# A change to a kernel

A Trainium2 kernel in Tile. Each change is traced through the code before it is run; then its result is given, and at the end why.

## The inputs

From the reference program:

~~~python
D_MODEL = 1024
BATCH = 1
SEQ = 1024
DEPTH = 1
SSM_GROUP = 16
SSM_GROUPS = D_MODEL // 32
SSM_WIDTH = SSM_GROUP * SSM_GROUPS
SSM_STATE = 64
DT_MIN = 1e-3
DT_MAX = 1e-1
FOX_HEAD_DIM = 64
FOX_HEADS = D_MODEL // 128
FOX_WIDTH = FOX_HEADS * FOX_HEAD_DIM
Q_BLOCK = 128
MEM_LEN = 256
MEM_HEADS = 4
MEM_HEAD_DIM = 128
MEM_WIDTH = MEM_HEADS * MEM_HEAD_DIM
FFN_HIDDEN = -(-8 * D_MODEL // (3 * 256)) * 256
N_BRANCHES = 2
RMS_EPS = 1e-6
SPLIT_Q = SSM_WIDTH
SPLIT_K = SPLIT_Q + FOX_WIDTH
SPLIT_V = SPLIT_K + FOX_WIDTH
SPLIT_F = SPLIT_V + FOX_WIDTH
SPLIT_G = SPLIT_F + FOX_HEADS
IN_WIDTH = SPLIT_G + N_BRANCHES * D_MODEL
kernel_name = "hybrid_s5_fox_gated_block"
~~~

The reference program's inputs, by name, type and shape:

~~~text
x: float32 [1, 1024, 1024]
mem: float32 [1, 256, 1024]
norm_mix: float32 [1, 1024]
w_in: float32 [1, 1024, 4104]
b_forget: float32 [1, 8]
lam_re: float32 [1, 32, 64]
lam_im: float32 [1, 32, 64]
log_dt: float32 [1, 32]
b_re: float32 [1, 32, 64, 16]
b_im: float32 [1, 32, 64, 16]
c_re: float32 [1, 32, 16, 64]
c_im: float32 [1, 32, 16, 64]
d_skip: float32 [1, 512]
w_glu: float32 [1, 512, 2048]
w_fox_o: float32 [1, 512, 1024]
w_mix_out: float32 [1, 1024, 1024]
norm_mem_q: float32 [1, 1024]
norm_mem_kv: float32 [1, 1024]
w_mem_q: float32 [1, 1024, 512]
w_mem_kv: float32 [1, 1024, 1024]
w_mem_o: float32 [1, 512, 1024]
norm_ffn: float32 [1, 1024]
w_ffn_in: float32 [1, 1024, 5632]
w_ffn_out: float32 [1, 2816, 1024]
norm_final: float32 [1024]
~~~

## The kernel

This version passes the check below. Parts that the changes do not touch are left out, as marked.

~~~python
from collections import namedtuple
from contextlib import ExitStack
import concourse.bass as bass
import concourse.tile as tile
from concourse import mybir
from concourse.masks import make_identity
from concourse._compat import with_exitstack
F32 = mybir.dt.float32
F32R = mybir.dt.float32r
I32 = mybir.dt.int32
BF16 = mybir.dt.bfloat16
AF = mybir.ActivationFunctionType
# ... lines 13 to 16 left out
P = 128
D = 1024
L = 1024
# ... lines 20 to 22 left out
DH = 64
ML = 256
MH = 4
FH = 2816
EPS = 1e-6
SLOT = 1040
WSLOT = 1088
# ... lines 30 to 38 stand in the diff
Fm Fn G D0 D1 D2 F0 F1 D3 F2 F3 X24 Qm Qn R-1 Tm0 Tm1 Tm2 Tm3 Em0 Em1 W0 Em2 Em3 X6 W1 K0 D4 W2 K1 Q0 M D5 W3 j0 Q1 R0 k0 F4 K2 Q2 j1 W4 k1 S0v K3 F5 Q3 R1 j2 S1v W5 k2 V0 D6 j3 S2v k3 V1 S3v F6 | F7 D7 L T00 E00 T01 E01 T02 E02 T03 E03 W6 Q4 Q5 R2
T04 E04 T05 E05 V2 D8 T06 E06 T07 E07 W7 V3 S4v S5v W8 v D9 U00 Q6 Q7 R3 S6v S7v W9 Da u00
T10 E10 T11 E11 U10 Wa T12 E12 T13 E13 Db u10 T14 E14 U20 Wb T15 E15 T16 E16 T17 E17 u20 U30 P0 u30 P1 U01 P2 u01 U11 u11 P3 U21 P4 u21 U31 P5 u31
"""
EXTRA = (5, 8, 8, 10, 11, 11, 14, 15, 15, 17, 18, 18, 21, 22, 22, 24, 24, 25, 25, 28, 29, 29, 31)
MAGIC = 12582912.0
RSQRT_BITS = 1597463007.0
# ... lines 46 to 52 left out
MULT = [*range(1, 9), *range(0, 128, 8), *range(0, 1024, 128)]
# ... lines 54 to 62 left out
class Act:
    def __init__(self, pool, tag, bufs, nk, n, kg=2, name="a", lazy=False):
        self.kg, self.width = kg, D // kg
        def mk(s, k, h):
            return pool.tile([P, D], F32R, tag=tag, bufs=bufs, name=f"{name}{s}{k}_{h}") \
                .rearrange("p (k c) -> p k c", k=kg)
        def half(h):
            for k in range(nk // kg):
                for s, t in (("h", self.hi), ("l", self.lo)):
                    t[k][h] = mk(s, k, h)
        n_h = n // self.width
        self.hi, self.lo = [[[None] * n_h for _ in range(nk // kg)] for _ in range(2)]
        self.half = half
# ... lines 76 to 87 left out
def weave(main, side, lead=0):
    n, m, done = len(main) - lead, len(side), 0
    for i, f in enumerate(main):
# ... lines 91 to 95 left out
class Shared:
    def __init__(self, pool):
        self.pool = pool
    def tmp(self, name, dt=F32):
        return self.pool.tile([P, D], dt, tag="tmp", bufs=6, name=name)
    def half(self, name, dt=F32):
        return self.pool.tile([P, 512], dt, tag="half", bufs=8, name=name)
class Block:
    BANKS = {"mm": 3, "sc": 2, "pv": 2, "misc": 1}
    def __init__(self, ctx, tc):
        self.tc, self.nc = tc, tc.nc
        nc = self.nc
        self.V, self.A, self.G, self.T, self.S = nc.vector, nc.scalar, nc.gpsimd, nc.tensor, nc.sync
        self.const = ctx.enter_context(tc.tile_pool(name="const", bufs=1))
        self.small = ctx.enter_context(tc.tile_pool(name="small", bufs=3))
        self.wpool = ctx.enter_context(tc.tile_pool(name="wpool", bufs=4))
        self.dram = ctx.enter_context(tc.tile_pool(name="dram", bufs=1, space=DRAM))
# ... lines 113 to 119 left out
    def bank(self, tag=None):
        if tag is None:
            self.nbank = (self.nbank + 1) % 5
            tag = ("mm", "sc", "mm", "sc", "mm")[self.nbank]
        return self.psum.tile([P, 512], F32, tag=tag, bufs=self.BANKS[tag], name=tag)
    def wload(self, src, pool_lo=False):
        cols = src.shape[-1]
        raw = self.wpool.tile([P, SLOT], F32, tag="raw", bufs=2, name="raw")
        self.S.dma_start(raw[:, :cols], src)
        hi = self.wpool.tile([P, WSLOT], F32R, tag="whi", name="whi")
        lo = self.wpool.tile([P, WSLOT], F32R, tag="wlo", name="wlo")
        self.split(hi[:, :cols], lo[:, :cols], raw[:, :cols], pool_lo)
        return hi, lo
    def wblock(self, src, nk, pool_lo=False):
        n = src.shape[-1]
        return tuple(t[:, :n].rearrange("p (k c) -> p k c", k=nk) for t in self.wload(src, pool_lo))
    def mm3(self, ps, lh, ll, rh, rl, first, last):
        T = self.T
        T.matmul(ps, lh, rh, start=first, stop=False)
        T.matmul(ps, lh, rl, start=False, stop=False)
        T.matmul(ps, ll, rh, start=False, stop=last)
    def gemm_t(self, ps, wh, wl, act, h, nk, k0=0):
        for k in range(nk):
            rh, rl = act.rhs(k, h)
            self.mm3(ps, wh[:, k0 + k, :], wl[:, k0 + k, :], rh, rl, k == 0, k == nk - 1)
    def split(self, hi, lo, src, pool_lo=False):
        self.A.copy(hi, src)
        (self.G if pool_lo else self.V).tensor_sub(lo, src, f32(hi))
    def rstd(self, src):
        ss = self.small.tile([P, 2], F32, name="ss")
        for i in range(2):
            self.A.activation(self.junk, src[:, 512 * i:512 * i + 512], AF.Square, scale=1.0 / 32, accum_out=ss[:, i:i + 1])
        return self.rsqrt(ss, parts=2)
    def rsqrt(self, ms, parts=1):
        G, n = self.G, ms.shape[-1] // parts
# ... lines 155 to 159 left out
        G.tensor_tensor(out=r, in0=v, in1=self.mhalf[:, 0:n], op=ALU.pow)
        G.tensor_tensor(out=t, in0=r, in1=r, op=ALU.mult)
        G.tensor_tensor(out=t, in0=t, in1=v, op=ALU.mult)
        G.tensor_scalar(out=t, in0=t, scalar1=-0.5, scalar2=1.5, op0=ALU.mult, op1=ALU.add)
        G.tensor_tensor(out=r, in0=t, in1=r, op=ALU.mult)
        return r
    def rsqrt_dve(self, a, b):
        V = self.V
        v, m, ri = [self.small.tile([P, 1], dt, name=s) for s, dt in (("fv", F32), ("fm", F32), ("fr", I32))]
        r = f32(ri)
        V.tensor_scalar(out=v, in0=a, scalar1=b, scalar2=None, op0=ALU.add)
        V.tensor_scalar(out=ri, in0=v.bitcast(I32), scalar1=-0.5, scalar2=RSQRT_BITS, op0=ALU.mult, op1=ALU.add)
        V.tensor_scalar(out=m, in0=v, scalar1=-0.5, scalar2=None, op0=ALU.mult)
        for _ in range(3):
# ... lines 174 to 176 left out
    def bcast_gain(self, pool, g):
        gb = pool.tile([P, D], F32, tag="gbc", bufs=1, name="gbc")
        self.S.dma_start(gb, g.partition_broadcast(P))
        return gb
    def norm_scale(self, xs, src, r, gb, pool=False):
# ... lines 182 to 187 left out
        ps = self.bank(bank)
# ... lines 189 to 199 left out
        ps = self.bank("misc")
        one = self.ident.bitcast(BF16)
        for _ in range(n):
            self.T.matmul(ps[:, :2 * P], one[:, :P], one, start=True, stop=True)
    def exp_parts(self, tile_, X):
        V = self.V
        xc, k, r, p = [tile_(s) for s in ("xc", "k", "r", "p")]
        V.tensor_scalar(out=xc, in0=X, scalar1=-87.0, scalar2=88.0, op0=ALU.max, op1=ALU.min)
        V.tensor_scalar(out=k, in0=xc, scalar1=INV_LN2, scalar2=MAGIC, op0=ALU.mult, op1=ALU.add)
        V.tensor_scalar(out=k, in0=k, scalar1=-MAGIC, scalar2=None, op0=ALU.add)
        V.scalar_tensor_tensor(out=r, in0=k, scalar=-LN2_HI, in1=xc, op0=ALU.mult, op1=ALU.add)
        V.scalar_tensor_tensor(out=r, in0=k, scalar=-LN2_LO, in1=r, op0=ALU.mult, op1=ALU.add)
        V.tensor_scalar(out=p, in0=r, scalar1=EXP_C[0], scalar2=None, op0=ALU.mult)
# ... lines 213 to 215 left out
        V.tensor_scalar(out=ib, in0=k, scalar1=127.0, scalar2=8388608.0, op0=ALU.add, op1=ALU.mult)
        return p, f32(ib)
    def sincos(self, pool, tmp_pool, X, n, tag):
        V = self.V
# ... lines 220 to 222 left out
        V.tensor_scalar(out=k, in0=X, scalar1=INV_2PI, scalar2=MAGIC, op0=ALU.mult, op1=ALU.add)
        V.tensor_scalar(out=k, in0=k, scalar1=-MAGIC, scalar2=None, op0=ALU.add)
        V.scalar_tensor_tensor(out=h, in0=k, scalar=-TWO_PI_1, in1=X, op0=ALU.mult, op1=ALU.add)
        V.scalar_tensor_tensor(out=h, in0=k, scalar=-TWO_PI_2, in1=h, op0=ALU.mult, op1=ALU.add)
        V.scalar_tensor_tensor(out=h, in0=k, scalar=-TWO_PI_3, in1=h, op0=ALU.mult, op1=ALU.add)
        V.tensor_scalar(out=h, in0=h, scalar1=0.5, scalar2=None, op0=ALU.mult)
        V.tensor_mul(h2, h, h)
        V.tensor_scalar(out=s, in0=h2, scalar1=SIN_C[0], scalar2=None, op0=ALU.mult)
        for a in SIN_C[1:]:
            V.scalar_tensor_tensor(out=s, in0=s, scalar=a, in1=h2, op0=ALU.add, op1=ALU.mult)
        V.scalar_tensor_tensor(out=s, in0=s, scalar=1.0, in1=h, op0=ALU.add, op1=ALU.mult)
        V.tensor_scalar(out=c, in0=h2, scalar1=COS_C[0], scalar2=None, op0=ALU.mult)
        for a in COS_C[1:]:
            V.scalar_tensor_tensor(out=c, in0=c, scalar=a, in1=h2, op0=ALU.add, op1=ALU.mult)
        sn, cs = tl("sn"), tl("cs")
        V.scalar_tensor_tensor(out=sn, in0=c, scalar=1.0, in1=s, op0=ALU.add, op1=ALU.mult)
        V.tensor_scalar(out=sn, in0=sn, scalar1=2.0, scalar2=None, op0=ALU.mult)
        V.tensor_mul(cs, s, s)
        V.tensor_scalar(out=cs, in0=cs, scalar1=-2.0, scalar2=1.0, op0=ALU.mult, op1=ALU.add)
        return sn, cs, s
@with_exitstack
def hybrid_block_kernel(ctx: ExitStack, tc: tile.TileContext, x, mem, norm_in, w_u, w_qk, w_v, w_gate, b_forget,
                        ssm_par, w_glu, w_fox_o, w_mix_out, norm_mem_q, w_mem_q, w_mem_kv, w_mem_o,
                        norm_ffn, w_ffn_in, w_ffn_out, norm_final, out):
    B = Block(ctx, tc)
    nc, V, A, G, T, S = B.nc, B.V, B.A, B.G, B.T, B.S
# ... lines 249 to 255 left out
    gate_d = B.dram.tile([2 * D, L], F32, name="gate_d")
# ... lines 257 to 262 left out
    big = ctx.enter_context(tc.tile_pool(name="big", bufs=16))
    uT = Act(big, "big", 16, 8, L, name="u")
    with tc.tile_pool(name="ssm", bufs=1) as sp:
        s5 = S5(B, sp, ssm_par)
        with tc.tile_pool(name="xin", bufs=1) as xp:
            stage_in(B, xp, s5, x, mem, norm_in, w_u, w_mem_kv, uT, u_d, kv_d)
        with tc.tile_pool(name="qp", bufs=1, reuse_waits="tile") as qp:
            stage_ssm(B, s5, qp, uT, w_gate, gate_d, u_d, y_d, yo_d, w_ffn_in, f_d)
    sh = Shared(ctx.enter_context(tc.tile_pool(name="sh", bufs=1, reuse_waits="tile")))
    glu = Glu(B, sh, big, yo_d, w_glu, gate_d)
    with tc.tile_pool(name="fox", bufs=1, reuse_waits="tile") as fp:
        Fox(B, fp, sh, uT, w_qk, w_v, b_forget[0], cum_d, rd_d, att_d).run(
            glu, mix_sums(B, sh, w_mix_out, ms_d))
    with tc.tile_pool(name="st2", bufs=1, reuse_waits="tile") as s2:
        stage_tail(B, big, s2, sh, xt, glu, att_d, gate_d, kv_d, w_fox_o, w_mix_out, ms_d, f_d, norm_mem_q, w_mem_q,
                   w_mem_o, norm_ffn[0], w_ffn_in, w_ffn_out, norm_final, out)
def stage_in(B, xp, s5, x, mem, norm_in, w_u, w_mem_kv, uT, u_d, kv_d):
    V, A, T, S, small = B.V, B.A, B.T, B.S, B.small
    junk = xp.tile([P, D], BF16, name="junk")
    mT = Act(xp, "mT", 4, 8, ML, kg=4, name="m")
    tiles, ss, rs, raw, w, ps, us, kv = {}, {}, {}, {}, {}, {}, [], []
    names = {"m": -2, "n": -1, **{str(t): t for t in range(NT)}}
    gain = xp.tile([P, 16], F32, name="gain")
    def fetch(t):
        tiles[t] = xp.tile([P, D], F32, tag="xt", bufs=8, name="xt")
        S.dma_start(tiles[t], mem[(t + 2) * P:(t + 3) * P, :] if t < 0 else x[t * P:(t + 1) * P, :])
# ... lines 289 to 299 left out
    def scale(t, on):
# ... lines 301 to 328 left out
    def wget(i):
        raw[i] = xp.tile([P, D], F32, tag="raw", bufs=2, name="rawx") if i % 4 > 1 else \
            B.wpool.tile([P, SLOT], F32, tag="raw", bufs=2, name="raw")[:, :D]
        S.dma_start(raw[i], w_mem_kv[i] if i < 8 else w_u[i - 8])
    def wsplit(i, pool):
        hl = [B.wpool.tile([P, WSLOT], F32R, tag=t_, name=t_)[:, :D] for t_ in ("whi", "wlo")]
# ... lines 335 to 348 left out
    def keys_out(h):
        if not kv:
            kv.extend(xp.tile([P, D], F32R, tag="kv", bufs=4, name="kv") for _ in range(4))
        cs = slice(h * ML, (h + 1) * ML)
# ... lines 353 to 372 left out
    def ssm_in(q, h):
        ps["u", q, h] = B.bank("mm")
        B.gemm_t(ps["u", q, h], *w[8 + q], uT, h, 8)
    def ssm_out(q, h):
# ... lines 377 to 379 left out
        A.copy(uv[:, :, 64 * h:64 * h + 64], ps.pop(("u", q, h)).rearrange("p (c t) -> p t c", t=8))
# ... lines 381 to 383 left out
    half = lambda a: (-1 if a[0] == "m" else int(a[0]), int(a[1]))
    acts = {"F": lambda a: fetch(names[a]), "G": lambda a: S.dma_start(gain, norm_in), "Q": lambda a: square(names[a]),
            "R": lambda a: root(int(a)), "M": lambda a: spread(), "S": lambda a: scale(names[a[0]], a[1:]),
            "T": lambda a: turn(*half(a)), "E": lambda a: evac(*half(a)),
# ... lines 388 to 390 left out
            "u": lambda a: ssm_out(int(a[0]), int(a[1])), "L": lambda a: s5.load(),
            "P": lambda a: next(prep, None), "X": lambda a: B.warm(int(a))}
    def take(steps):
        for step in steps.split():
            acts[step[0]](step[1:])
    first, rest = ORDER_IN.split("|")
    A.activation(junk[:, 0:2], B.mhalf, AF.Square)
    with B.tc.manual_schedule():
        take(first)
    B.tc.no_sync_barrier()
    take(rest)
def ffn_operands(B, pool, w_ffn_in, f_d, j):
    V, S = B.V, B.S
    r = {}
    def fetch():
        for i in range(2):
            r[i] = pool.tile([P, D], F32, name=f"fr{i}")
            S.dma_start(r[i], w_ffn_in[j, i])
    def put(n, src):
        st = pool.tile([P, D], F32R, tag="fst", bufs=2, name="fst")
        B.split(st[:, :512], st[:, 512:], src)
# ... lines 412 to 417 left out
    return [fetch] + [lambda n=n: step(n) for n in (1, 2, 3, 5, 6, 4, 7)]
def y_operands(B, pool, y_d, yo_d, p):
    V, S = B.V, B.S
    r = {}
    def fetch():
        for h in range(2):
            r[h] = pool.tile([P, D], F32, name=f"fr{h}")
            for q in range(2):
                S.dma_start(r[h][:, 512 * q:512 * q + 512].rearrange("p (t c) -> p t c", t=4),
                            y_d[2 * p + q, 4 * h:4 * h + 4].rearrange("t m g c -> (m g) t c"))
    def put(n, src):
        st = pool.tile([P, D], F32R, tag="fst", bufs=2, name="fst")
        B.split(st[:, :512], st[:, 512:], src)
# ... lines 431 to 443 left out
    return [fetch] + [lambda n=n: step(n) for n in (1, 2, 5, 7, 6, 3)]
def stage_ssm(B, s5, qp, uT, w_gate, gate_d, u_d, y_d, yo_d, w_ffn_in, f_d):
    A, S = B.A, B.S
    s5.qp = qp
    w, gs = {}, {}
    def gate(j, h):
        if h == 0:
            w[j] = B.wblock(w_gate[j], 8)
        ps = B.bank()
        B.gemm_t(ps, *w[j], uT, h, 8)
        if h == 0:
            gs[j] = qp.tile([P, D], F32, tag="gs", bufs=2, name="gs")
        done = A.activation(by_step(gs[j], h), columns_of(ps), AF.Sigmoid).ins
        if h == 1:
            A.dma_start(gate_d[j * P:(j + 1) * P, :], gs.pop(j))
        return done
    gates = [lambda j=j, h=h: gate(j, h) for j in range(16) for h in range(2)]
    s5.weights(0)
    todo = {}
    for q in range(4):
        todo[4 + 7 * q] = [lambda q=q: s5.turn_weights(q)]
        todo[5 + 7 * q] = [lambda q=q: s5.states(q, u_d)] + ([lambda q=q: s5.weights(q + 1)] if q < 3 else [])
        todo[9 + 7 * q] = [lambda q=q: s5.out(q), lambda q=q: s5.store(q, y_d)]
# ... lines 467 to 469 left out
    for i, f in enumerate(gates):
        for g in todo.get(i, []):
            g()
        if i in EXTRA:
            with B.tc.issue_after(done):
                for _ in range(EXTRA.count(i)):
                    extra.pop(0)()
# ... lines 477 to 479 left out
def mix_sums(B, sh, w_mix_out, ms_d):
    w = {}
    def fetch(p):
        w[p] = sh.tmp("wm1"), sh.tmp("wm2")
        for i in range(2):
            B.S.dma_start(w[p][i], w_mix_out[2 * p + i])
    def sums(p, part):
        w1, w2 = w[p]
        b11, b12, b21, b22 = w1[:, :512], w1[:, 512:], w2[:, :512], w2[:, 512:]
        for n, o, i in ((5, b11, b12), (7, b12, b22), (6, b22, b11), (4, b21, b22))[2 * part:2 * part + 2]:
            B.V.tensor_add(o, o, i)
            B.S.dma_start(ms_d[n, p // 2][:, 512 * (p % 2):512 * (p % 2) + 512], o)
    return [[lambda p=p: fetch(p) for p in range(4)], [lambda p=p, i=i: sums(p, i) for p in range(4) for i in range(2)]]
def stage_tail(B, big, s2, sh, x, glu, att_d, gate_d, kv_d, w_fox_o, w_mix_out, ms_d, f_d, g_cols, w_mem_q, w_mem_o, g_ffn,
               w_ffn_in, w_ffn_out, g_fin, out):
    nc, V, A, G, T, S, small, ident = B.nc, B.V, B.A, B.G, B.T, B.S, B.small, B.ident
    NS2 = 16
    def bslot(dt=F32, name="b"):
        return big.tile([P, D], dt, tag="big", name=name)
    def slot(dt=F32, name="t"):
        return s2.tile([P, D], dt, tag="t", bufs=NS2, name=name)
    tmp = sh.tmp
    def load(src, name):
        t_ = sh.half(name)
        S.dma_start(t_, src)
# ... lines 505 to 534 stand in the diff
        def op(n):
            src = {1: a11, 2: a12, 5: a21, 6: a11, 3: a12, 4: a22}.get(n)
            if n == 7:
                src = sh.half("m7")
                V.tensor_sub(src, a11, a21)
            elif n == 5:
                V.tensor_sub(a21, a22, a21)
            elif n == 6:
                V.scalar_tensor_tensor(out=a11, in0=a21, scalar=-1.0, in1=a11, op0=ALU.mult, op1=ALU.subtract)
            elif n == 3:
                V.scalar_tensor_tensor(out=a12, in0=a11, scalar=-1.0, in1=a12, op0=ALU.mult, op1=ALU.subtract)
            late = p == 1 or p == 2 and n not in (3, 4)
            t_ = (bslot if late else slot)(F32R, "mo")
            ops[n, p] = t_[:, :512], t_[:, 512:]
            B.split(*ops[n, p], src)
        return [(i, p, lambda n=n: op(n)) for i, n in enumerate((1, 2, 7, 5, 6, 3, 4))]
    def drain(n):
# ... lines 552 to 591 stand in the diff
    msets = [[B.bank(t_) for t_ in tags] for tags in (("mm", "mm", "mm", "sc"), ("misc", "pv", "pv", "sc"))]
    wm = {}
    def residual(t):
        H[t] = bslot(name=f"h{t}")
        S.dma_start(H[t], x[t])
    def mix_weights(n):
        for q in range(2):
            raw = B.wpool.tile([P, SLOT], F32, tag="raw", bufs=2, name="raw")[:, :D]
            if n > 3:
                S.dma_start(raw, ms_d[n, q])
            else:
                for i in range(2):
                    S.dma_start(raw[:, 512 * i:512 * i + 512],
                                w_mix_out[2 * (2 * q + i) + (n > 1)][:, 512 * (n > 2):512 * (n > 2) + 512])
            hl = [B.wpool.tile([P, WSLOT], F32R, tag=t_, name=t_)[:, :D] for t_ in ("whi", "wlo")]
            B.split(*hl, raw)
            for i in range(2):
                wm[n, 2 * q + i] = [t_[:, 512 * i:512 * i + 512] for t_ in hl]
    def mix(n, p, i):
        hi, lo = ops[n, p]
        wh, wl = wm[n, p]
        ps = msets[n in (2, 7, 4)][i]
        gi = slice(i * P, (i + 1) * P)
        for k, (l_, r_) in enumerate(((hi, wh), (hi, wl), (lo, wh))):
# ... lines 616 to 621 left out
        V.tensor_tensor(out=h, in0=h, in1=msets[n in (2, 7, 4)][i], op=op)
# ... lines 623 to 625 left out
    def norm_rows(t):
        xs = xss[t] = bslot(name="xs")
        V.tensor_scalar(out=xs, in0=H[t], scalar1=B.rstd(H[t]), scalar2=None, op0=ALU.mult)
    def norm_cols(half, k):
        ps = B.bank(("misc", "pv", "pv")[k % 3])
        for i in range(4):
            T.transpose(ps[:, i * P:(i + 1) * P], xss[4 * half + i][:, k * P:(k + 1) * P], ident)
        g = gcol[:, k:k + 1]
        hi, lo = u2.rhs(k, half)
        A.activation(hi, ps, AF.Copy, scale=g)
        V.scalar_tensor_tensor(out=lo, in0=ps, scalar=g, in1=f32(hi), op0=ALU.mult, op1=ALU.subtract)
    mix_weights(1)
    drain(2)
# ... lines 639 to 641 left out
    for m, n in enumerate(MORDER[:5]):
        for p in range(4):
            for i in range(4):
                mix(n, p, i)
            drain(3)
# ... lines 647 to 652 left out
    u2.half(0)
    steps = [(n, i) for n in (4, 3) for i in range(4)]
    for m, (n, i) in enumerate(steps):
# ... lines 656 to 663 left out
        if m % 4 == 3:
            wq += [B.wblock(w_mem_q[h], 8) for h in range(len(wq), len(wq) + 2)]
    u2.half(1)
    qT = Act(big, "big", 16, 4, L, name="mq")
    def mem_q(h, hf):
        ps = B.bank()
        B.gemm_t(ps, *wq[h], u2, hf, 8)
        B.split(*qT.rhs(h, hf), ps)
# ... lines 672 to 679 left out
    kth, ktl, vh, vl = [slot(F32R, "kv") for _ in range(4)]
    gf = B.bcast_gain(s2, g_ffn)
    sc = float(DH * 2) ** -0.5
    pts, oT, pes = {}, {}, {}
    def mem_scores(hf, b, tt):
        t = 4 * hf + tt
        pe = sh.half("pe")
        mx = small.tile([P, 2], F32, name="mx")
        sm = small.tile([P, 2], F32, name="sm")
        ps = B.bank("mm")
# ... lines 690 to 694 left out
        V.tensor_reduce(out=mx, in_=ps.rearrange("p (h k) -> p h k", h=2), axis=AX.X, op=ALU.max)
        V.tensor_scalar(out=mx, in0=mx, scalar1=-sc, scalar2=None, op0=ALU.mult)
        for i in range(2):
            A.activation(pe[:, i * ML:(i + 1) * ML], ps[:, i * ML:(i + 1) * ML], AF.Exp, bias=mx[:, i:i + 1],
                         scale=sc, accum_out=sm[:, i:i + 1])
        V.reciprocal(sm, sm)
        pev = pe.rearrange("p (h k) -> p h k", h=2)
        G.tensor_tensor(out=pev, in0=pev, in1=sm.unsqueeze(2).to_broadcast([P, 2, ML]), op=ALU.mult)
        pes[hf, b, tt] = pe
    def mem_turn(hf, b, tt):
        pe = pes.pop((hf, b, tt))
        if tt == 0:
            pts[b] = [(tmp("pth", F32R), tmp("ptl", F32R)) for _ in range(2)]
        pt = B.bank("misc")
        for i in range(4):
            T.transpose(pt[:, i * P:(i + 1) * P], pe[:, i * P:(i + 1) * P], ident)
        for i in range(2):
            hi, lo = [p_.rearrange("p (k c) -> p k c", k=2)[:, :, tt * P:(tt + 1) * P] for p_ in pts[b][i]]
            B.split(hi, lo, pt[:, 2 * i * P:2 * (i + 1) * P].rearrange("p (k c) -> p k c", k=2))
    def mem_values(hf, b):
        if b == 0:
            oT[hf] = [[(bslot if hf else slot)(F32R, n) for _ in range(2)] for n in ("oh", "ol")]
        oh, ol = oT[hf]
        for i in range(2):
            ps = B.bank("pv")
            for kt in range(2):
                cs = slice(kt * 512 + (2 * b + i) * P, kt * 512 + (2 * b + i + 1) * P)
                ks = slice(512 * kt, 512 * kt + 512)
                B.mm3(ps, vh[:, cs], vl[:, cs], pts[b][i][0][:, ks], pts[b][i][1][:, ks], kt == 0, kt == 1)
            B.split(oh[b][:, i * 512:(i + 1) * 512], ol[b][:, i * 512:(i + 1) * 512], ps)
# ... lines 725 to 734 left out
    steps = [(hf, b, tt) for hf in range(2) for b in range(2) for tt in range(4)]
# ... lines 736 to 771 left out
        ps = [B.turn(xs, b, ("misc", "pv")[b]) for b in range(2)]
# ... lines 773 to 786 left out
        V.scalar_tensor_tensor(out=a12, in0=a11, scalar=-1.0, in1=a12, op0=ALU.mult, op1=ALU.subtract)
# ... lines 788 to 797 left out
    raws, wts, ev = {}, {}, {}
    def w_fetch(j):
        raws[j] = B.wpool.tile([P, SLOT], F32, tag="raw", bufs=2, name="raw")[:, :D], tmp("rawb")
# ... lines 801 to 807 left out
    def ring(tag):
        return lambda dt, name: B.wpool.tile([P, WSLOT], dt, tag=tag, name=tag)[:, :D]
    def wpair():
        return [B.wpool.tile([P, WSLOT], F32R, tag=t_, name=t_)[:, :D] for t_ in ("whi", "wlo")]
# ... lines 812 to 862 left out
        V.scalar_tensor_tensor(out=c1, in0=c1, scalar=-1.0, in1=b3, op0=ALU.mult, op1=ALU.subtract)
# ... lines 864 to 867 left out
        V.scalar_tensor_tensor(out=g[:, :512], in0=b1, scalar=-1.0, in1=a0, op0=ALU.mult, op1=ALU.mult)
# ... lines 869 to 879 left out
    def gated(p):
        ge, go = gs.pop(2 * p), gs.pop(2 * p + 1)
        a11, a21, a12, a22 = ge[:, :512], ge[:, 512:], go[:, :512], go[:, 512:]
        s24, s3 = slot(name="s24"), sh.half("s3")
        for n, a_ in ((1, a11), (2, a12), (4, a22)):
            S.dma_start(c_d[n, p], a_)
        V.tensor_sub(s3, a11, a21)
        V.tensor_sub(a21, a22, a21)
        V.scalar_tensor_tensor(out=s24[:, :512], in0=a21, scalar=-1.0, in1=a11, op0=ALU.mult, op1=ALU.subtract)
        V.scalar_tensor_tensor(out=s24[:, 512:], in0=s24[:, :512], scalar=-1.0, in1=a12, op0=ALU.mult,
                               op1=ALU.subtract)
        for n, a_ in ((7, s3), (5, a21), (6, s24[:, :512]), (3, s24[:, 512:])):
            S.dma_start(c_d[n, p], a_)
# ... lines 893 to 935 left out
    for j in range(2, NF):
# ... lines 937 to 945 left out
        if j % 2:
            out_fetch(j // 2, f.ins)
        else:
            gated(j // 2 - 1)
# ... lines 950 to 954 left out
    def o_get(m):
        n, p = seq[m]
        r_ = slot(name="or")
# ... lines 958 to 964 left out
        hl = wpair() if m < 4 else (bslot(F32R, "oh"), bslot(F32R, "ol"))
        B.split(*hl, r_)
        ops[m] = hl
    def o_mm(m, i):
        n, p = seq[m]
        hi, lo = ops[m]
        ps = sets[n in (2, 7, 4)][i]
        gi = slice(i * P, (i + 1) * P)
        for k, (l_, r_) in enumerate(((hi, hi), (hi, lo), (lo, hi))):
# ... lines 974 to 979 left out
        V.tensor_tensor(out=h, in0=h, in1=sets[n in (2, 7, 4)][i], op=op)
    def square(t, c):
        return A.activation(B.junk, Hf[t][:, 512 * c:512 * c + 512], AF.Square, scale=1.0 / 32,
                     accum_out=ssq[:, 2 * t + c:2 * t + c + 1])
    def finish(t):
        r = B.rsqrt(ssq[:, 2 * t:2 * t + 2], parts=2)
        for c in range(2):
            cs = slice(512 * c, 512 * c + 512)
# ... lines 988 to 992 left out
    sets = [[B.bank(t_) for t_ in ("sc", "sc", "misc", "mm")]]
# ... lines 994 to 998 left out
    gated(NP - 1)
    out_sums(NP - 1, 1)
    gfin = B.bcast_gain(s2, g_fin)
    sets.append([B.bank(t_) for t_ in ("mm", "mm", "pv", "pv")])
    for m, (n, p) in enumerate(seq):
# ... lines 1004 to 1009 left out
        if n < 3 and p in (2, 4, 6, 8):
            t = 4 * (n - 1) + p // 2 - 1
            Hf[t] = slot(name="hf")
# ... lines 1013 to 1021 left out
    h0, h1 = slice(0, 512), slice(512, D)
    rs, hg = {}, {}
    for i in range(2):
        raw = B.wpool.tile([P, SLOT], F32, tag="raw", bufs=2, name="hg")
        hg[2 * i], hg[2 * i + 1] = raw[:, h0], raw[:, h1]
    def gained(t, out_, cs):
        V.tensor_mul(out_, Hf[t][:, cs], gfin[:, cs])
    def scaled(t, on, cs):
        src = Hf[t][:, cs] if cs is h0 else hg[t]
        if on is A:
            A.activation(Hf[t][:, cs], src, AF.Copy, scale=rs[t])
        else:
            V.tensor_scalar(out=Hf[t][:, cs], in0=src, scalar1=rs[t], scalar2=None, op0=ALU.mult)
    def store(t, cs, q=S):
# ... lines 1036 to 1046 left out
    V.tensor_scalar(out=part, in0=ssq[:, 6:7], scalar1=EPS, scalar2=None, op0=ALU.add)
    with B.tc.manual_schedule():
# ... lines 1049 to 1056 left out
        store(0, slice(0, D))
# ... lines 1058 to 1060 left out
        store(1, slice(0, D))
# ... lines 1062 to 1064 left out
        store(2, slice(0, D))
        rs[3] = B.rsqrt_dve(part, ssq[:, 7:8])
        scaled(3, V, h1)
        store(3, h1)
        scaled(3, A, h0)
        store(3, h0, A)
# ... lines 1071 to 1087 stand in the diff
        for i, n in enumerate(names):
            self.w[j, n] = [t[:, 256 * i:256 * i + 256].rearrange("p (k c) -> p k c", k=2) for t in pair]
    def sums(self, j):
        G = self.B.G
# ... lines 1092 to 1097 stand in the diff
        wh, wl = self.w.pop((j, n))
        for k in range(2):
            hi, lo = self.y[n, k]
            for i, (l_, r_) in enumerate(((wh, hi), (wh, lo), (wl, hi))):
                self.B.T.matmul(ps, l_[:, k, :], r_, start=first and k == 0 and i == 0, stop=k == 1 and i == 2,
                                skip_group_check=True)
    def steps(self, j):
        B, ev = self.B, self.ev
# ... lines 1106 to 1112 stand in the diff
            b2 = B.bank("mm" if j < 3 else "sc")
            self.prod(j, 2, b2, True)
            B.V.tensor_add(self.out[j][:, :512], self.out[j][:, :512], b2)
        def p6():
            self.prod(j, 6, ev[j, 1], False)
            B.A.copy(self.out[j][:, 512:], ev[j, 1])
        def p7():
            ev[j, 3] = B.bank("mm" if early else "pv")
            self.prod(j, 7, ev[j, 3], True)
        def p5():
            if early:
                t = self.sh.tmp("gv")
                self.val[j] = t[:, :512], t[:, 512:]
            else:
                self.val[j] = [self.sh.half("gv") for _ in range(2)]
            v = self.val[j][1]
            self.prod(j, 5, ev[j, 1], False)
            B.A.copy(v, ev[j, 1])
# ... lines 1131 to 1150 stand in the diff
    def load(self):
        raw = self.sp.tile([P, 1584 + len(MULT)], F32, name="par")
        self.B.S.dma_start(raw, self.raw)
        v3 = lambda o: raw[:, o:o + 256].rearrange("p (j n) -> p j n", j=16)
        self.par = raw[:, 0:48]
        self.cT, self.braw = [v3(48), v3(304)], [v3(560), v3(816)]
        self.dm = raw[:, 1072:1584].rearrange("p (g m) -> p g m", g=GRP)
        self.mult = raw[:, 1584:]
    def prepare(self, xp):
        B, sp, cT, bb, par = self.B, self.sp, self.cT, self.braw, self.par
        V, A, G = B.V, B.A, B.G
# ... lines 1162 to 1166 left out
        V.scalar_tensor_tensor(out=dt, in0=p_, scalar=1.0, in1=s_, op0=ALU.add, op1=ALU.mult)
# ... lines 1168 to 1177 left out
        V.scalar_tensor_tensor(out=R.rearrange("p j k -> p (j k)"), in0=p_, scalar=1.0, in1=s_, op0=ALU.add, op1=ALU.mult)
        p1, s1 = [t_.rearrange("p (j k) -> p j k", j=16)[:, :, 0] for t_ in (p_, s_)]
        em = pt("em", [16])
        V.scalar_tensor_tensor(out=em, in0=s1, scalar=-1.0, in1=s1, op0=ALU.add, op1=ALU.bypass)
# ... lines 1182 to 1185 left out
        sn, cs, sh = [t_.rearrange("p (j k) -> p j k", j=16)
# ... lines 1187 to 1192 left out
        for t_, tr in zip(self.la, (cs, sn)):
            V.tensor_mul(t_, R, tr[:, :, 0:8])
        for t_, s2 in zip(self.ld, self.la):
# ... lines 1196 to 1200 left out
        V.tensor_mul(t1, sh[:, :, 0], sh[:, :, 0])
# ... lines 1202 to 1234 left out
    def slot(self, name, bufs=1):
        return self.qp.tile([P, D], F32, tag=name, bufs=bufs, name=name)
    def weights(self, q):
        B, t2 = self.B, self.t2
        V, A, G = B.V, B.A, B.G
        j4 = slice(4 * q, 4 * q + 4)
# ... lines 1241 to 1253 left out
        Gm = self.slot("Gm", 2)
# ... lines 1255 to 1257 left out
        for o in range(2):
            G.tensor_tensor(out=gv[0], in0=bpow(self.la[0], 8), in1=bvec(self.cT[o], 8), op=ALU.mult)
            G.tensor_tensor(out=gv[1], in0=bpow(self.la[1], 8), in1=bvec(self.cT[1 - o], 8), op=ALU.mult)
            for two in range(2):
                h = slice(64 * two, 64 * two + 64)
# ... lines 1263 to 1282 left out
    def turn_weights(self, q):
        B = self.B
        V, A, G, T, S = B.V, B.A, B.G, B.T, B.S
# ... lines 1286 to 1305 left out
    def states(self, q, u_d):
        B, t2 = self.B, self.t2
        V, A, G, T, S = B.V, B.A, B.G, B.T, B.S
# ... lines 1309 to 1360 left out
class Fox:
# ... lines 1362 to 1364 left out
    def values_of_v(self, fetches, sums):
# ... lines 1366 to 1379 left out
        for b, (c0, n) in ((1, (256, 264)), (0, (0, 256))):
            for t in range(NT):
# ... lines 1382 to 1397 left out
                if i in (1, 2, 3, 4, 10, 12, 13, 14):
                    if i < 8:
                        sums.pop(0)()
                    else:
                        with B.tc.issue_after(self.logged):
                            sums.pop(0)()
                if i in (3, 5):
                    fetches[2 + i // 5]()
    def log_forget(self):
        B, fp, V, S = self.B, self.fp, self.B.V, self.B.S
        bfb = self.bfb
        both = self.sh.half("logf"), self.sh.half("logf")
        tmp = [t_[:, 64 * i:64 * i + 64] for t_ in both for i in range(8)]
        xl, ax, ee, s_, s2 = tmp[:5]
        V.tensor_tensor(out=xl.rearrange("p (t h) -> p t h", t=NT), in0=self.fl,
# ... lines 1413 to 1415 left out
        pp, sc = B.exp_parts(lambda s: tmp[5 + "xc k r p ib".split().index(s)], ax)
        V.scalar_tensor_tensor(out=ee, in0=pp, scalar=1.0, in1=sc, op0=ALU.add, op1=ALU.mult)
# ... lines 1418 to 1426 left out
        self.logged = V.scalar_tensor_tensor(out=xl, in0=ee, scalar=-2.0, in1=xl, op0=ALU.mult, op1=ALU.add).ins
        self.logf = xl
    def cumulate(self):
        B, fp, xl = self.B, self.fp, self.logf
        V, A, G, T, S = B.V, B.A, B.G, B.T, B.S
        cum = fp.tile([NH, L], F32, tag="num", name="cum")
        ones8 = self.sh.half("ones8")[0:NH]
        G.memset(ones8, 1.0)
        for b in range(2):
            ps = B.bank(("misc", "pv")[b])
# ... lines 1437 to 1443 left out
        for b in range(2):
            cs = slice(512 * b, 512 * b + 512)
# ... lines 1446 to 1448 left out
    def setup(self):
        fp, G = self.fp, self.B.G
        self.hb = [[self.sh.tmp("hb", F32R) if i == 0 else fp.tile([P, L], F32R, name=f"hb{s}") for s in range(4)]
# ... lines 1452 to 1465 left out
    def project(self, h):
# ... lines 1467 to 1469 left out
        def load():
            raw = B.wpool.tile([P, SLOT], F32, tag="raw", bufs=2, name="raw")[:, :D]
            S.dma_start(raw, self.w_qk[h])
            wh = B.wpool.tile([P, WSLOT], F32R, tag="whi", name="whi")[:, :D]
            wl = B.wpool.tile([P, WSLOT], F32R, tag="wlo", name="wlo")[:, :D]
            B.split(wh, wl, raw)
            self.pj[h] = [t.rearrange("p (k c) -> p k c", k=8) for t in (wh, wl)]
        def part(hf, k):
            if k == 0:
                self.pj[h, hf] = B.bank("mm")
# ... lines 1480 to 1482 left out
        def evac(hf):
            cs = slice(512 * hf, 512 * hf + 512)
            S.dma_start(f32(K1[64:66, cs]), self.cum_d[h][:, cs])
            S.dma_start(f32(Q1[66:68, cs]), self.cum_d[h][:, cs])
            ps = self.pj.pop((h, hf))
            A.activation(Q1[0:64, cs], ps[0:64, :], AF.Copy, scale=0.125)
# ... lines 1489 to 1492 left out
            A.activation(Q2[0:64, cs], ps[0:64, :], AF.Copy, scale=0.125)
            A.copy(K2[64:128, cs], ps[64:128, :])
        return Projection(load, [lambda hf=hf, k=k: part(hf, k) for hf in range(2) for k in range(8)],
                          [lambda: evac(0), lambda: evac(1)])
    def row_max(self, h):
        B = self.B
        K1, K2, Q1, Q2 = self.hb[h % 2]
        def unit(qb, b):
# ... lines 1501 to 1505 left out
            ps = B.bank("misc" if qb%2 else "mm")
            B.T.matmul(ps[:, :n], Q1[0:68, qb * P:(qb + 1) * P], K1[0:68, 512 * b:512 * b + n], start=True, stop=True)
            if b == qb // 4:
                B.V.tensor_tensor_reduce(out=B.junk[:, :n], in0=ps[:, :n], in1=self.tri[:, 512 - n:512], scale=1.0,
# ... lines 1510 to 1513 left out
    def max_row(self, h):
        B = self.B
        mc = self.mc.pop(h)
        B.V.tensor_tensor(out=mc[:, 0, :], in0=mc[:, 0, :], in1=mc[:, 1, :], op=ALU.max)
        pm = B.bank("misc")
# ... lines 1519 to 1522 left out
    def scores(self, h, qc, kt):
        B, fp = self.B, self.fp
        V, A, G, T = B.V, B.A, B.G, B.T
        K1, K2, Q1, Q2 = self.hb[h % 2]
        off = max(0, kt * P - 512 * qc)
        q = slice(512 * qc + off, 512 * qc + 512)
        k = slice(kt * P, (kt + 1) * P)
        ps = B.bank("sc")
        T.matmul(ps[:, off:], K1[0:69, k], Q1[0:69, q], start=True, stop=False)
        T.matmul(ps[:, off:], K2[:, k], Q2[:, q], start=False, stop=True)
        if kt * P >= 512 * qc:
            V.tensor_add(ps[:, off:off + P], ps[:, off:off + P], self.trk)
# ... lines 1535 to 1541 stand in the diff
        else:
            A.copy(ph[:, off:], pf[:, off:])
            V.tensor_sub(pl[:, off:], pf[:, off:], f32(ph[:, off:]))
        self.hi_todo.append((h, qc, kt, off, ph, pl))
    def values_hi(self):
        u = h, qc, kt, off, ph, pl = self.hi_todo.pop(0)
        self.lo_todo.append(u)
        if kt == 0:
            if qc == 0:
                self.num[h] = self.fp.tile([65, L], F32, tag="num", name="num")
            self.pvs[h, qc] = self.B.bank("pv")
        ps = self.pvs[h, qc]
        va, vl = self.vh[kt // 2][:, kt % 2, h, :], self.vl[kt // 2][:, kt % 2, h * DH:(h + 1) * DH]
        self.B.T.matmul(ps[0:65, off:], va, ph[:, off:], start=kt == 0, stop=False)
        self.B.T.matmul(ps[0:64, off:], vl, ph[:, off:], start=False, stop=False)
    def values_lo(self):
        h, qc, kt, off, ph, pl = self.lo_todo.pop(0)
        ps = self.pvs[h, qc]
        last = kt == 4 * qc + 3
        self.B.T.matmul(ps[0:65, off:], self.vh[kt // 2][:, kt % 2, h, :], pl[:, off:], start=False, stop=last)
# ... lines 1562 to 1565 left out
    def finish(self, h):
        B, S = self.B, self.B.S
        num = self.num.pop(h)
# ... lines 1569 to 1573 left out
        self.spread[h] = S.dma_start(rb, self.rd_d[h].partition_broadcast(64)).ins
# ... lines 1575 to 1577 left out
        B.split(hi, lo, num[0:64, :])
        for i, a in enumerate((hi, lo)):
            S.dma_start(self.att_d[i, h * DH:(h + 1) * DH, :], f32(a))
    def run(self, glu, extra):
        B, fp, S = self.B, self.fp, self.B.S
        self.values_of_v(*extra)
        self.setup()
        def load_y(n):
# ... lines 1586 to 1591 stand in the diff
            pro[h].load()
        for f in pro[0].parts[:8] + pro[0].evac[:1] + pro[0].parts[8:] + pro[0].evac[1:]:
            f()
        for f in pro[1].parts[:8] + pro[1].evac[:1]:
            f()
        weave(pro[1].parts[8:], self.row_max(0))
# ... lines 1598 to 1600 left out
        for h in range(NH):
            side = {i: [] for i in range(12)}
            late = h == NH - 2
            if late:
                for i, f in enumerate(pro[h + 1].parts[8:]):
                    side[i // 2].append(f)
                side[3].append(pro[h + 1].evac[1])
            if h + 1 < NH:
                for i, f in enumerate(self.row_max(h + 1)):
                    side[(RSLOT_LATE if late else RSLOT)[i]].append(f)
                side[9].append(lambda: self.max_row(h + 1))
            if h + 2 < NH:
                n = 8 if h + 3 == NH else 16
                for i, f in enumerate(pro[h + 2].parts[:n]):
# ... lines 1615 to 1617 left out
                    side[11].append(pro[h + 2].evac[1])
            if h + 3 < NH:
                side[5].append(pro[h + 3].load)
            if late:
                for i, n in YLATE:
                    side[i].append(lambda n=n: load_y(n))
                side[GSLOT[0]].append(lambda: glu.load(0))
# ... lines 1625 to 1632 stand in the diff
            for i, u in enumerate(units):
                self.scores(h, *u)
                for f in side[i]:
                    f()
                if len(self.hi_todo) > 2:
                    self.values_hi()
# ... lines 1639 to 1644 left out
def _laid_out(inputs):
# ... lines 1646 to 1655 left out
    glu = f["w_glu"][0].reshape(4, 8, 16, 2 * D).transpose(0, 2, 1, 3)[[0, 2, 1, 3]].reshape(512, 2 * D)
    pair = lambda a: a.reshape(16, 2 * 64).T
# ... lines 1658 to 1661 left out
    par = np.concatenate([pair(f["lam_re"][0]), pair(f["lam_im"][0]), np.repeat(f["log_dt"][0].reshape(16, 2), 64, axis=1).T,
# ... lines 1663 to 1667 left out
    out = {
# ... lines 1669 to 1675 left out
        "w_glu": np.concatenate([columns(glu[:, D:], P), columns(glu[:, :D], P)], axis=2),
        "w_fox_o": columns(f["w_fox_o"][0], 2 * P),
# ... lines 1678 to 1688 left out
def kernel(**inputs):
# ... lines 1690 to 1699 left out
    for i, (shape, dtype) in enumerate(_OUTS):
# ... lines 1701 to 1707 left out
~~~

## The check

Each version is built for the chip and then run in the instruction-level simulator with its race detector on. The run must end, and the outputs must be finite and agree with the reference within bounds. A version can fail by a data race, a semaphore race, a deadlock, NaN or inf, wrong values, a read of memory that it has not written, or a refusal by the build. The simulator fills memory that was never written with NaN and refuses most reads of bytes that still belong to an earlier tile. Tile gives a tile its slot at its first write; tiles of one tag take their slots in the order in which the code first writes them, while other ready work may be reordered; a deadlock over slots is found when the kernel is built.

## Change 1, to the kernel above

~~~diff
--- before.py
+++ after.py
@@ -30,9 +30,10 @@
 NEG = -1.0e30
 PSLOT = (0, 0, 1, 2, 3, 3, 4, 5, 5, 6, 7, 8, 9, 10, 10, 11)
 RSLOT = (0, 1, 2, 3, 4, 4, 5, 5, 6, 6, 7, 7)
-YLATE = ((0, 1), (2, 2), (4, 6), (6, 7))
-YLAST = ((0, 5), (1, 3), (2, 4))
-GSLOT = (6, 0, 1, 4, 7, 11)
+YLATE = ((0, 1), (1, 2), (3, 6), (5, 7), (8, 5), (10, 3))
+YLAST = ((0, 4),)
+GSLOT = (6, 0, 1, 3, 4, 6, 7, 8)
+GATE_POOL = True
 POOL_LO = True
 RSLOT_LATE = (0, 1, 2, 3, 4, 4, 5, 5, 6, 6, 7, 7)
 ORDER_IN = """
@@ -505,30 +506,31 @@
         return t_
     fox, sgs, ops, todo = {}, {}, {}, []
     aT = Act(s2, "t", NS2, 4, L, name="at")
-    for k in range(4):
+    fraw, gbs = {}, {}
+    def att_load(k):
         for h in range(2):
             for i, dst in enumerate(aT.rhs(k, h)):
                 S.dma_start(f32(dst), att_d[i, k * P:(k + 1) * P, 512 * h:512 * h + 512])
-    def fox_weights(p):
-        if p > 2:
-            fox[p] = B.wblock(w_fox_o[p], 4)
-            return
-        raw = B.wpool.tile([P, SLOT], F32, tag="raw", bufs=2, name="raw")[:, :D]
-        S.dma_start(raw, w_fox_o[p])
-        pair = [bslot(F32R, "wf") for _ in range(2)]
-        B.split(*pair, raw)
+    def fox_fetch(p):
+        fraw[p] = B.wpool.tile([P, SLOT], F32, tag="raw", bufs=2, name="raw")[:, :D]
+        S.dma_start(fraw[p], w_fox_o[p])
+    def fox_split(p):
+        pair = [bslot(F32R, "wf") for _ in range(2)] if p < 3 else \
+            [B.wpool.tile([P, WSLOT], F32R, tag=tag, name=tag)[:, :D] for tag in ("whi", "wlo")]
+        B.split(*pair, fraw.pop(p))
         fox[p] = [t_.rearrange("p (k c) -> p k c", k=4) for t_ in pair]
-    def fox_part(j):
+    def fox_gates(j):
+        gbs[j] = [load(gate_d[D + j * P:D + (j + 1) * P, 512 * h:512 * h + 512], "gb") for h in range(2)]
+    def fox_half(j, h):
         fh, fl = fox[j // 2]
         o = (j % 2) * P
-        sg = sgs[j] = glu.out.pop(j)
-        for h in range(2):
-            cs = slice(512 * h, 512 * h + 512)
-            po = B.bank(("misc", "sc")[h])
-            B.gemm_t(po, fh[:, :, o:o + P], fl[:, :, o:o + P], aT, h, 4)
-            gb = load(gate_d[D + j * P:D + (j + 1) * P, cs], "gb")
-            V.tensor_mul(gb, gb, po)
-            V.tensor_add(sg[:, cs], sg[:, cs], gb)
+        if h == 0:
+            sgs[j] = glu.out.pop(j)
+        po = B.bank(("misc", "sc")[h])
+        B.gemm_t(po, fh[:, :, o:o + P], fl[:, :, o:o + P], aT, h, 4)
+        gb = gbs[j][h]
+        V.tensor_mul(gb, gb, po)
+        V.tensor_add(sgs[j][:, 512 * h:512 * h + 512], sgs[j][:, 512 * h:512 * h + 512], gb)
     def operands(p):
         e, o = sgs.pop(2 * p), sgs.pop(2 * p + 1)
         a11, a21, a12, a22 = e[:, 512:], e[:, :512], o[:, 512:], o[:, :512]
@@ -552,40 +554,81 @@
         for f in todo[:n]:
             f[2]()
         del todo[:n]
-    later = [[], [], glu.steps(2)[2:]] + [glu.steps(j) for j in range(3, 8)]
-    for j in range(2, 8):
-        if j < 7:
-            glu.load(j + 1)
-        for f in later[j][-5:-2]:
-            f()
-        if j == 2:
-            glu.gate(0)
-            glu.gate(1)
-        drain(2)
-        if j < 7:
-            for f in later[j + 1][:2]:
-                f()
-            glu.sums(j + 1)
-        for f in later[j][-2:]:
-            f()
-        glu.gate(j)
-        drain(2)
-        if j == 2:
-            fox_weights(0)
-        if j > 2:
-            fox_part(j - 3)
-            if j % 2 == 0:
-                fox_weights(j // 2 - 1)
-                todo.extend(operands((j - 3) // 2))
-            drain(4)
-    for j in range(5, 8):
-        if j == 5:
-            fox_weights(3)
-        fox_part(j)
-        if j % 2:
-            todo.extend(operands(j // 2))
-            todo.sort(key=lambda f: f[:2])
-        drain(j - 4)
+    steps = {j: glu.steps(j) for j in range(3, 8)}
+    steps[2] = glu.tail
+    def products():
+        glu.fetch(3)
+        for j in range(3):
+            glu.gates(j)
+        glu.rest(2)
+        for k in range(4):
+            att_load(k)
+        for j in range(2, 8):
+            p6, p7, p5, p3, p4 = steps[j][-5:]
+            if j < 7:
+                glu.split(j + 1, (1, 2, None, 3))
+            p6()
+            if j > 2:
+                glu.gated(j - 1)
+                glu.gates(j)
+            else:
+                fox_fetch(0)
+                fox_split(0)
+            p7()
+            p5()
+            if j == 2:
+                for i in range(2):
+                    glu.gate(i)
+                    for h in range(2):
+                        glu.gate_value(i, h)
+            glu.gate_value(j, 1)
+            if j < 7:
+                glu.sums(j + 1)
+                for f in steps[j + 1][:2]:
+                    f()
+            if j == 2:
+                for i in range(2):
+                    glu.gated(i)
+            drain(2)
+            if j > 2:
+                fox_gates(j - 3)
+            p3()
+            p4()
+            glu.gate_value(j, 0)
+            drain(2)
+            if j < 7:
+                glu.rest(j + 1)
+            if j < 6:
+                glu.fetch(j + 2)
+            if j > 2:
+                fox_half(j - 3, 0)
+                glu.gate(j)
+                drain(1)
+                fox_half(j - 3, 1)
+                if j % 2 == 0:
+                    if j == 4:
+                        todo.extend(operands(0))
+                    fox_fetch(j // 2 - 1)
+                    fox_split(j // 2 - 1)
+                drain(1)
+            else:
+                glu.gate(j)
+        glu.gated(7)
+        todo.extend(operands(1))
+        fox_fetch(3)
+        fox_split(3)
+        for j in range(5, 8):
+            fox_gates(j)
+            for h in range(2):
+                fox_half(j, h)
+                drain(1)
+            if j % 2:
+                todo.extend(operands(j // 2))
+                todo.sort(key=lambda f: f[:2])
+    glu.spare = lambda: slot(name="sg")
+    with B.tc.manual_schedule():
+        products()
+    B.tc.no_sync_barrier()
     MORDER = (1, 2, 6, 7, 5, 4, 3)
     H = {}
     u2 = Act(s2, "t", NS2, 8, L, name="u2", lazy=True)
@@ -1071,17 +1114,22 @@
 class Glu:
     def __init__(self, B, sh, big, yo_d, w_glu, gate_d):
         self.B, self.sh, self.big, self.yo_d, self.w_glu, self.gate_d = B, sh, big, yo_d, w_glu, gate_d
-        self.y, self.w, self.raw, self.ev, self.out, self.val = {}, {}, {}, {}, {}, {}
+        self.y, self.w, self.raw, self.ev, self.out, self.val, self.ga = {}, {}, {}, {}, {}, {}, {}
     def load_y(self, n):
         for p in range(2):
             t = self.big.tile([P, D], F32R, tag="big", name="yo")
             self.B.S.dma_start(f32(t), self.yo_d[p, n])
             self.y[n, p] = t[:, :512], t[:, 512:]
     def load(self, j):
-        B = self.B
-        raw = self.raw[j] = B.wpool.tile([P, SLOT], F32, tag="raw", bufs=2, name="raw")[:, :D]
-        B.S.dma_start(raw, self.w_glu[j])
+        self.fetch(j)
         self.split(j, (1, 2, None, 3))
+    def fetch(self, j):
+        self.raw[j] = self.B.wpool.tile([P, SLOT], F32, tag="raw", bufs=2, name="raw")[:, :D]
+        self.B.S.dma_start(self.raw[j], self.w_glu[j])
+    def gates(self, j):
+        self.ga[j] = [self.sh.half("ga") for _ in range(2)]
+        for h, ga in enumerate(self.ga[j]):
+            self.B.S.dma_start(ga, self.gate_d[j * P:(j + 1) * P, 512 * h:512 * h + 512])
     def split(self, j, names, pool_lo=False):
         pair = [self.B.wpool.tile([P, WSLOT], F32R, tag=t, name=t)[:, :D] for t in ("whi", "wlo")]
         self.B.split(*pair, self.raw[j], pool_lo)
@@ -1092,6 +1140,7 @@
         b11, b21, b12, b22 = [self.raw[j][:, 256 * i:256 * i + 256] for i in range(4)]
         for d, a in ((b21, b22), (b11, b12), (b12, b22), (b21, b11), (b22, b11)):
             G.tensor_add(d, d, a)
+    def rest(self, j):
         self.split(j, (5, 4, 7, 6), POOL_LO)
         del self.raw[j]
     def prod(self, j, n, ps, first):
@@ -1106,7 +1155,7 @@
         early = j < 2
         def p1():
             ev[j, 1] = B.bank("mm")
-            self.out[j] = self.sh.tmp("sg")
+            self.out[j] = self.spare() if j == 6 else self.sh.tmp("sg")
             self.prod(j, 1, ev[j, 1], True)
             B.A.copy(self.out[j][:, :512], ev[j, 1])
         def p2():
@@ -1131,20 +1180,20 @@
             B.V.scalar_tensor_tensor(out=v, in0=v, scalar=-1.0, in1=ev[j, 3], op0=ALU.mult, op1=ALU.subtract)
         def p3():
             self.prod(j, 3, ev[j, 1], False)
-            B.A.activation(self.val[j][0], ev.pop((j, 1)), AF.Copy, scale=-1.0)
+            self.mark = B.A.activation(self.val[j][0], ev.pop((j, 1)), AF.Copy, scale=-1.0).ins
         def p4():
             self.prod(j, 4, ev[j, 3], False)
             B.V.tensor_add(self.out[j][:, 512:], self.out[j][:, 512:], ev.pop((j, 3)))
         return [p1, p2, p6, p7, p5, p3, p4]
+    def gate_value(self, j, h):
+        v = self.val[j][h]
+        self.B.G.tensor_mul(v, v, self.ga[j][h])
     def gate(self, j):
-        B, g = self.B, self.out[j]
-        B.A.activation(g, g, AF.Sigmoid)
+        self.B.A.activation(self.out[j], self.out[j], AF.Sigmoid)
+    def gated(self, j):
         for h, v in enumerate(self.val.pop(j)):
             cs = slice(512 * h, 512 * h + 512)
-            ga = self.sh.half("ga")
-            B.S.dma_start(ga, self.gate_d[j * P:(j + 1) * P, cs])
-            B.G.tensor_mul(v, v, ga)
-            B.V.tensor_mul(g[:, cs], g[:, cs], v)
+            self.B.V.tensor_mul(self.out[j][:, cs], self.out[j][:, cs], v)
 class S5:
     def __init__(self, B, sp, par):
         self.B, self.sp, self.raw = B, sp, par
@@ -1535,7 +1584,7 @@
         ph = self.sh.half("ph", F32R)
         pl = fp.tile([P, 512], F32R, tag="pl", bufs=4, name="pl")
         pf = self.sh.half("pf")
-        A.activation(pf[:, off:], ps[:, off:], AF.Exp)
+        self.exp = A.activation(pf[:, off:], ps[:, off:], AF.Exp).ins
         if (qc, kt) in ((0, 2), (1, 0), (1, 2), (1, 4)):
             V.tensor_copy(ph[:, off:], pf[:, off:])
             G.tensor_sub(pl[:, off:], pf[:, off:], f32(ph[:, off:]))
@@ -1586,6 +1635,7 @@
             with B.tc.issue_after(self.spread[NH - 4]):
                 glu.load_y(n)
         g0, g1, g2 = [glu.steps(j) for j in range(3)]
+        glu.tail = g2
         filler = g0[:5] + g1[:2] + g0[5:] + g1[2:5] + g2[:2] + g1[5:]
         pro = [self.project(h) for h in range(NH)]
         for h in range(3):
@@ -1625,8 +1675,8 @@
             if h == NH - 1:
                 for i, n in YLAST:
                     side[i].append(lambda n=n: load_y(n))
-                for i, f in zip(GSLOT[1:], (lambda: glu.sums(0), lambda: glu.load(1), lambda: glu.sums(1),
-                                            lambda: glu.load(2), lambda: glu.sums(2))):
+                for i, f in zip(GSLOT[1:], (lambda: glu.sums(0), lambda: glu.rest(0), lambda: glu.load(1), lambda: glu.sums(1),
+                                            lambda: glu.rest(1), lambda: glu.load(2), lambda: glu.sums(2))):
                     side[i].append(f)
                 for i, f in enumerate(filler):
                     side[i * 12 // len(filler)].append(f)
~~~

### Trace

1. The diff in order.
   - Constants: `YLATE`, `YLAST` and `GSLOT` (now 8 entries) move the y loads (tag `big`) and Glu's weight work (tags `raw`, `whi`, `wlo`). `GATE_POOL` is defined.
   - Tail: `fox_weights` becomes `fox_fetch`/`fox_split`. `fox_part` becomes `fox_gates`/`fox_half` (tag `half`, banks misc/sc). Loading `aT` (tag `t`) moves into `att_load`.
   - Tail loop: becomes `products()` under `manual_schedule`, then `no_sync_barrier`.
   - Glu: `load` is divided into `fetch` and `split`. `gates` preloads `ga`. `rest` leaves `sums`. `gate` divides into `gate_value`, `gate` and `gated`. `out[6]` comes from `spare()`, tag `t`.
   - Fox: `glu.tail = g2`, a seven-item list in the zip, and an unused mark `self.exp`; Glu's `p3` sets another, `self.mark`.

2. Does the Fox head-7 sequence pair correctly? `GSLOT[1:]` is 0,1,3,4,6,7,8, seven entries for seven lambdas. `filler` has 5+2+2+3+2+2 = 16 items, at slots 0,0,1,2,3,3,4,5,6,6,7,8,9,9,10,11.
   - Slot 0: sums(0), p1(0), p2(0). Slot 1: rest(0), then p6(0), which pops `w[0,6]`, just made.
   - Slot 3: load(1), p5(0), p1(1). Slot 4: sums(1), p2(1). Slot 5: p3(0).
   - Slot 6: rest(1), p4(0), p6(1). Slot 7: load(2). Slot 8: sums(2). Slot 9: p1(2), p2(2).
   - Slots 10 and 11: p3(1), p4(1).
   
   Every name exists before its pop, because GSLOT items are appended before the fillers.

3. Are y operands present, with room in `big`? Loads are 1,2,6,7,5,3 in head 6 and 4 in head 7 slot 0. All seven precede p6(0) and its successors. `uT` occupies 16 tiles, 8 per half. Half 0's last reader, `pro[7].parts[:8]`, runs in head 5, and y1,y2,y6,y7 need 8 tiles. y5 comes at slot 8, while half 1's last reads, `side[i // 2]`, end at slot 3. By the end y holds 14. The `spread[4]` ordering target is an earlier head. No shortage.

4. `raw` has bufs=2. In Fox, raw0 dies at rest(0), before load(1); raw1 dies at rest(1) in slot 6, before load(2). In `products`, `fetch(3)` joins raw2, and `glu.rest(2)` frees raw2. `fox_fetch(0)` then joins raw3, freed by `fox_split(0)`.
   - j=2 ends with rest(3), then fetch(4).
   - j=4: rest(5), fetch(6), `fox_fetch(1)`, `fox_split(1)`.
   - j=5: rest(6), fetch(7). j=6: rest(7), no fetch, `fox_fetch(2)`.
   
   At most two are live. `whi`/`wlo` (4 each): 2a,2b,3a are live at j=2; p3(2) and p4(2) release two before rest(3). Steady peak is three.

5. Could the order inside manual scheduling need a slot freed only later? Tag `half`, 8 slots: gates(0..2) take 6. p5(2) first writes `val[2][1]`, making 7; `val[2][0]` is first written in p3, after `gate_value(0,*)`, `gate_value(1,*)` and `gate_value(2,1)` have read five ga tiles.
   - j=3: gated(2) reads both val[2] halves, then gates(3) takes 2, val[3] 2, gb 2.
   - j=5 adds one `m7`; still at most 7. At j=7 the same without `m7`.
   
   Every releasing access stands earlier in code.

6. Tag `tmp`, 6 slots: out0, val0, out1, val1, out2 enter, five. p1(3) makes six. gated(0) and gated(1) follow and release val0 and val1, leaving four. p1(4) makes five, p1(5) six. p1(6) uses `spare`. p1(7) at j=6 needs out0 or out1 released by operands(0): its seven ops drain one at j=4's end, then 2+2+1+1 at j=5. That totals seven, before j=6. Closed, with no slack wasted.

7. Tag `t`, 16 slots: `aT` is 2 k-groups × hi/lo × 2 halves = 8. operands(0) writes 7, since `late` is false for p=0. `spare` is 1. Exactly 16. operands(1) goes to `bslot`; the p=2 ops drained inside are n=1,2,7, also `bslot`; operands(3) is only queued. So 16 is never exceeded inside.
   
   `big`: 14 y plus the pair of fox[0] = 16. `fox_split(1)` comes after `fox_half(1, 1)`, fox[0]'s last read; `fox_split(2)` after `fox_half(3, 1)`. operands(1) begins after p4(7), when y is dead.

8. Is data read before it is final? p5 ends with `V.scalar_tensor_tensor(out=v, in0=v, ...)`, so `gate_value(j, 1)` after p5 sees a finished half. p3 writes `val[j][0]`, and `gate_value(j, 0)` follows. `gate(j)` follows p4; `gated(j)` follows in the next trip, and gated(7) after the loop. fox_half(j-3) pops `out` only after that gating: out2 is gated at j=3 and popped at j=5. Each gb is fetched by `fox_gates` before its `fox_half`. Fox weights: half 0 needs fox[0] (j=2), half 2 needs fox[1] (j=4), half 4 at j=7 needs fox[2] (j=6). The product remains sigmoid × val × ga, with the same column halves.

9. Operands and PSUM. `gate_value` runs on GpSimd on SBUF tiles only; the Trainium skill forbids PSUM there, and val is SBUF in both branches. Banks: ev[j,1] and ev[j+1,1] use two of three mm; ev[j,3] is one pv; b2 and `fox_half` alternate sc, and misc has one user at a time. Each accumulation order, p1,p6,p5,p3 and p7,p4, is kept with one `first` per bank. The early p1(3) uses a different mm bank than ev[2,1].

10. Cross-engine cycles: every semaphore dependency and slot wait above points backwards in code, so in-order queues cannot form a cycle. S meets att_load, which waits on Fox's finish; nothing Fox needs stands behind it.

11. Does the slower draining break the mix? Inside `products`, 7+2+2+2 = 13 ops drain; the old loop drained 20. Remaining 15, sorted: (0,3),(1,3),(2,3),(3,1)... `drain(2)` makes n=1 and n=2 for p=3, so mix n=1 and n=2 find their operands. Four `drain(3)` in n=1 take 12 more; the last, (6,3), goes at n=2, p=0. n=6 comes third, so all are ready.
    - `big`: mo tiles now come later than before, releases unchanged, so live count is no larger at each code point.
    - `t`: 7+1+2+7 = 17, but ops[1,0] dies in n=1 and the spare dies after op 3 of p=3, both before the last mo write, at n=2.
    
    `residual` calls stand in left-out lines; the smaller live count covers them.

12. Forecast: no fault found. The riskiest new accesses are the exactly full `t` ring with `spare` and p1(7)'s `tmp`; the drain counts of step 6 and the `late` rule of step 7 close them. What remains uncertain is the manual scheduler's handling of a block after automatic code. The forecast is a pass.

Verdict before the run: it passes the check (chance of passing: 83 in 100).

### Result

The version passed the check.

## Why change 1 passed

A near version deadlocked:

~~~text
DeadlockException: Deadlock detected!
Tile sg_6315 (needed by I-6322, InstTensorCopy from kernel.py::1160) is waiting for a slot of tag 'tmp' of pool 'sh' (bufs=6); all of that tag's slots are held by sg_5438, sg_5543, sg_5693, sg_5868, sg_5951, sg_6064.
If the tiles on a line above must be live at the same time, raise bufs= for their tag or give some of them another tag.
  line 1753, in kernel: with _tile.TileContext(nc) as tc:
~~~

From that version to this one:

~~~diff
--- before.py
+++ after.py
@@ -590,5 +590,5 @@
                 for i in range(2):
                     glu.gated(i)
-            drain(1)
+            drain(2)
             if j > 2:
                 fox_gates(j - 3)
@@ -596,5 +596,5 @@
             p4()
             glu.gate_value(j, 0)
-            drain(1)
+            drain(2)
             if j < 7:
                 glu.rest(j + 1)
~~~

The tightest place is tag `tmp` of pool `sh`, six slots. `p1(7)` is issued in trip j=6, ahead of that trip's drains. By then out0 to out5 fill the six slots, since `self.spare() if j == 6` puts out6 in tag `t`. One of them must already be dead in code order.

In `operands(0)`, out0 supplies a11 and a21. Its last read is the sixth op, n=3, with `in0=a11`; out1 lasts to the seventh, n=4. The passing code drains 1 op at the end of j=4 and 2+2+1+1 in j=5: seven, one more than out0 needs.

With `drain(1)` in both changed places the count is 1+1+1+1+1 = 5. The n=3 op then stands behind `p1(7)`, inside `manual_schedule`. The message fits: an `sg` tile needed by `InstTensorCopy` finds all six `tmp` slots held by `sg` tiles. That these are out0 to out5 with out7 waiting is likely, from the count; the message gives ids only. The rule, from the message and the check's slot rule: a tile's first write waits for a slot, and here the release came later in the order.

On a chip. No chip run of this version is shown, and a pass in the simulator leaves that open.

The trace in hindsight. The forecast was right. Step 6 decided it: it named the tag, the waiting `p1(7)`, the holder to be released and the seven ops drained before j=6, all of which recount correctly. It did not say that the sixth op already frees out0, so the margin is one op. The recounts of step 2 (16 fillers, seven pairs), step 7 (8+7+1 = 16) and step 11 (13 drained, 15 left, 20 before) agree with the code. Steps 10 and 11 rest partly on left-out lines, the `residual` calls among them. The result settles step 12's doubt about a manually scheduled block after automatic code, for this kernel in the simulator.

To carry over. When a manually ordered block interleaves queued work with new tiles, count, for each tag that is full, the drained ops before the next first write, and compare with the op after which the first of its holders is dead.
